# A change to a kernel

A Trainium2 kernel in raw Bass. Each change is traced through the code before it is run; then its result is given, and at the end why.

## The inputs

From the reference program:

~~~python
D_MODEL = 1024
BATCH = 1
SEQ = 512
DEPTH = 1
CHUNK = 64
N_META = 16
LEAD_PAD = 112
QBLOCK = 128
MIX_WIDTH = D_MODEL
RET_HEADS = 4
RET_DIM = MIX_WIDTH // 2 // RET_HEADS
DSA_HEADS = 8
DSA_OUT_DIM = MIX_WIDTH // 2 // DSA_HEADS
DSA_KV_DIM = 128
DSA_QK_DIM = DSA_KV_DIM
IDX_HEADS = 8
IDX_DIM = 64
DSA_TOPK_MAX = 256
ROPE_THETA = 10000.0
PEER_HEADS = 8
PEER_NKEYS = 128
PEER_N_EXPERTS = PEER_NKEYS * PEER_NKEYS
PEER_KEY_DIM = 256
PEER_TOPK = 16
PEER_BLOCK = 128
EPS = 1e-6
NEG = -1e30
SPLIT_SIZES = (RET_HEADS * RET_DIM,) * 4 + (DSA_HEADS * DSA_QK_DIM, DSA_KV_DIM, DSA_KV_DIM,
                                            IDX_HEADS * IDX_DIM, IDX_DIM, IDX_HEADS)
IN_WIDTH = sum(SPLIT_SIZES)
kernel_name = "hybrid_retention_dsa_peer_meta"
_drawn_inputs = setup_inputs
def setup_inputs(seed: int = 0) -> dict:
    key = jax.random.key(seed)
    ks = jax.random.split(key, 12)
    f32 = jnp.float32
    x = jax.random.normal(ks[0], (BATCH, SEQ, D_MODEL), f32)
    meta_tokens = jax.random.normal(ks[1], (N_META, D_MODEL), f32)
    norm_mix = 1.0 + 0.02 * jax.random.normal(ks[2], (DEPTH, D_MODEL), f32)
    w_in = jax.random.normal(ks[3], (DEPTH, D_MODEL, IN_WIDTH), f32) * D_MODEL ** -0.5
    w_uv = jax.random.normal(ks[4], (DEPTH, DSA_HEADS, DSA_KV_DIM, DSA_OUT_DIM), f32) * DSA_KV_DIM ** -0.5
    w_out = jax.random.normal(ks[5], (DEPTH, MIX_WIDTH, D_MODEL), f32) * MIX_WIDTH ** -0.5
    norm_ffn = 1.0 + 0.02 * jax.random.normal(ks[6], (DEPTH, D_MODEL), f32)
    peer_wq = jax.random.normal(ks[7], (DEPTH, D_MODEL, PEER_HEADS, PEER_KEY_DIM), f32) * D_MODEL ** -0.5
    peer_subkeys = jax.random.normal(ks[8], (DEPTH, PEER_HEADS, 2, PEER_NKEYS, PEER_KEY_DIM // 2), f32) * (PEER_KEY_DIM // 2) ** -0.5
    peer_u = jax.random.normal(ks[9], (DEPTH, PEER_N_EXPERTS, D_MODEL), f32) * D_MODEL ** -0.5
    peer_v = jax.random.normal(ks[10], (DEPTH, PEER_N_EXPERTS, D_MODEL), f32) * PEER_HEADS ** -0.5
    norm_final = 1.0 + 0.02 * jax.random.normal(ks[11], (D_MODEL,), f32)
    return {"x": x, "meta_tokens": meta_tokens, "norm_mix": norm_mix, "w_in": w_in,
            "w_uv": w_uv, "w_out": w_out, "norm_ffn": norm_ffn, "peer_wq": peer_wq,
            "peer_subkeys": peer_subkeys, "peer_u": peer_u, "peer_v": peer_v,
            "norm_final": norm_final}
def setup_inputs(seed=0):
    import zlib
    import numpy as np
    out = dict(_drawn_inputs(seed))
    spreads = {}
    factors = {}
    for name, (base, spread) in spreads.items():
        noise = np.random.default_rng([zlib.crc32(name.encode()), seed]).standard_normal(out[name].shape)
        drawn = base * np.exp(spread * noise) if base else spread * noise
        out[name] = __import__('jax').numpy.asarray(drawn.astype(out[name].dtype))
    for name, factor in factors.items():
        out[name] = (out[name] * factor).astype(out[name].dtype)
    return out
~~~

## The kernel

This version passes the check below. Parts that the changes do not touch are left out, as marked.

~~~python
from contextlib import ExitStack
import numpy as np
import concourse.bass as bass
from concourse import mybir
P = 128
D = 1024
KT = D // P
META = 16
FRAMES = 512
NB = FRAMES // P
ROWS = META + FRAMES
CHUNK = 64
# ... lines 13 to 16 left out
PEER_HEADS, NKEYS, PEER_TOPK = 8, 128, 16
# ... lines 18 to 25 left out
U32 = mybir.dt.uint32
ALU = mybir.AluOpType
ACT = mybir.ActivationFunctionType
AX = mybir.AxisListType
# ... lines 30 to 42 left out
MISC_W = 256 + IDX_DIM + IDX_HEADS
FIRST_SPLIT = 4
ROUND_COST = 150
# ... lines 46 to 58 stand in the diff
    out = {}
    for name, d in (("rope128", RET_DIM), ("rope64", IDX_DIM)):
        inv = (f(10000.0) ** (-np.arange(0, d // 2, dtype=f) * f(2.0) / f(d))).astype(f)
# ... lines 62 to 80 left out
    out["iota"] = np.tile(np.arange(P, dtype=f), (P, 1))
    return out
def program(nc, io):
    with ExitStack() as ctx:
        in_phase, lasting = [], []
        def sem(name):
            in_phase.append(nc.alloc_semaphore(name))
            return in_phase[-1]
        def lasting_sem(name):
            lasting.append(nc.alloc_semaphore(name))
            return lasting[-1]
# ... lines 92 to 95 left out
        def sb(name, shape, dt=F32, c=None, side=None):
            return (c or ctx).enter_context(nc.sbuf_tensor(name, shape, dt, side=side))
        def sb_high(name, shape, dt=F32, c=None):
            return sb(name, shape, dt, c, "right")
        ident = sb("ident", [P, P])
        iota = sb("iota", [P, P])
        psum = ctx.enter_context(nc.psum_tensor("psum", [P, 8, 512], F32))
# ... lines 103 to 111 stand in the diff
            with ExitStack() as c:
                st = dict(
                    rq_t=sb("rq_t", [P, RET_HEADS, FRAMES], c=c),
                    rk_t=sb("rk_t", [P, RET_HEADS, ROWS], c=c),
                    rv=sb("rv", [P, NB + 1, 512], c=c),
                    gate=sb("gate", [P, NB, 512], c=c),
# ... lines 118 to 122 left out
                with ExitStack() as c2:
                    hi = sb("h_hi", [P, KT, ROWS], F32R, c=c2)
                    lo = sb("h_lo", [P, KT, ROWS], F32R, c=c2)
                    ws = WeightStream(c2, "in", lasting_sem, sb)
# ... lines 127 to 133 left out
            h2 = mixed
            with ExitStack() as c:
                high = ExitStack()
# ... lines 137 to 163 stand in the diff
def normed_inputs(c, hi, lo, mixed, st, ws, **base):
    spare = st["gate"][0:META].rearrange("p b n -> p (b n)")
    norm_rows(c, mixed, (spare[:, 0:D], spare[:, D:2 * D]), base["io"]["norm_mix"], hi, lo, None, "mix", ws=ws,
              **base)
def norm_rows(c, xs, meta, g_dram, hi, lo, sums, name, nc, io, sem, sb, psum, ident, iota, ws=None, **_):
# ... lines 169 to 173 left out
    ss = sums if sums is not None else sb("ss_" + name, [P, nblk], c=c)
# ... lines 175 to 183 left out
    turned = sem("turned_" + name)
# ... lines 185 to 191 left out
    with nc.Block() as block:
        @block.sync
        def _(sp):
            if meta:
                sp.dma_start(ident[:], io["ident"]).then_inc(ident_in, 16)
                for b in range(NB):
                    sp.dma_start(xs[:, b], io["x"][b * P:(b + 1) * P, :]).then_inc(rows_in[b], 16)
                sp.dma_start(xm, io["meta_tokens"]).then_inc(rows_in[NB], 16)
# ... lines 200 to 203 left out
            if meta:
                sp.dma_start(iota[:], io["iota"]).then_inc(iota_in, 16)
# ... lines 206 to 212 left out
        def _(dve):
            if meta:
                nc.vector.memset(ss[:], 1.0).then_inc(ss_init, 1)
# ... lines 216 to 282 left out
class WeightStream:
    def __init__(self, c, name, sem, sb, ring=WRING):
        self.ring = ring
        self.raw = sb("raw_" + name, [P, RAWRING, 512], c=c)
        self.hi = sb("whi_" + name, [P, ring, 512], F32R, c=c)
        self.lo = sb("wlo_" + name, [P, ring, 512], F32R, c=c)
        self.loaded = [sem(f"w_loaded_{name}{i}") for i in range(RAWRING)]
        self.hi_done = sem("w_hi_" + name)
        self.lo_done = sem("w_lo_" + name)
        self.used = sem("w_used_" + name)
def load_unit(sp, ws, u, pieces):
    if u >= RAWRING:
        sp.wait_ge(ws.lo_done, u - RAWRING + 1)
    at = 0
    for src in pieces:
# ... lines 298 to 327 left out
def project(c, hi, lo, st, mixed, ws, nc, io, sem, sb, psum, ident, **_):
# ... lines 329 to 350 left out
    copied = sem("plain_copied")
    outs = []
    for ci, (name, _, meta) in enumerate(CHUNKS):
# ... lines 354 to 361 left out
    order = list(range(NB))[::-1]
# ... lines 363 to 374 left out
    rounds_at, done, at = [[] for _ in outs], 0, first_round
# ... lines 376 to 381 left out
    def rows(b):
        return META if b == NB else P
# ... lines 384 to 395 left out
    with nc.Block() as block:
# ... lines 397 to 455 left out
        def dve_rotate(dve, i):
            n = nrot[i]
            _, name, b = outs[i]
            r, bank = rows(b), psum[:, i % 4, :]
# ... lines 460 to 546 left out
        def _(act):
            def copy_turned(i):
# ... lines 549 to 551 left out
                bank = psum[:, 4 + n % 2, :]
# ... lines 553 to 565 left out
            def copy_plain(i):
                _, name, b = outs[i]
                wait_output(act, i)
                r, bank = rows(b), psum[:, i % 4, :]
# ... lines 570 to 617 left out
def mixing(c, st, mixed, nc, io, sem, sb, psum, ident, **_):
# ... lines 619 to 640 left out
    def keys(j):
# ... lines 642 to 672 left out
    with nc.Block() as block:
# ... lines 674 to 680 left out
        def _(pe):
# ... lines 682 to 689 left out
            def weigh(h):
                pe.wait_ge(decayed, (h + 1) * (NB + 1))
                for b in range(NB):
                    for j in range(b + 2):
                        m, at = (META if j == 0 else P), b * P - queries(j)
# ... lines 695 to 752 left out
        def _(dve):
# ... lines 754 to 771 left out
            def normalize(h):
                cols = slice(h * P, (h + 1) * P)
# ... lines 774 to 777 left out
                nc.vector.tensor_tensor(mixed[:, :, cols], mixed[:, :, cols], st["gate"][:, :, cols],
                                        ALU.mult)
# ... lines 780 to 850 left out
def output_projection(c, mixed, h2, m_hi, m_lo, ss, wq, ut, nc, io, sem, sb, psum, ident, **_):
# ... lines 852 to 854 left out
    turned = sem("m_turned")
# ... lines 856 to 862 left out
    with nc.Block() as block:
# ... lines 864 to 878 left out
        def _(pe):
# ... lines 880 to 885 left out
            for half in range(2):
                for b in range(NB):
                    n = half * NB + b
                    bank = 4 + n if n < 4 else n - 4
                    for k in range(KT):
# ... lines 891 to 897 left out
                        cols = slice(b * P, (b + 1) * P)
# ... lines 899 to 918 left out
        def _(dve):
# ... lines 920 to 927 left out
            for n in range(2 * NB):
                half, b = divmod(n, NB)
                dve.wait_ge(projected, n + 1)
                bank = 4 + n if n < 4 else n - 4
                cols = slice(half * 512, half * 512 + 512)
                nc.vector.tensor_tensor(h2[:, b, cols], psum[:, bank, :], x[:, b, cols], ALU.add).then_inc(added, 1)
class TileStream:
    def __init__(self, c, name, sem, sb, psum, banks):
        self.raw = sb("ts_raw_" + name, [P, 2, KT, P], c=c)
        self.hi = sb("ts_hi_" + name, [P, 2, KT, P], F32R, c=c)
        self.lo = sb("ts_lo_" + name, [P, 2, KT, P], F32R, c=c)
        self.bank = [psum[:, b, :] for b in banks]
        self.loaded = [sem(f"ts_loaded_{name}{i}") for i in range(2)]
        self.hi_done = sem("ts_hi_" + name)
        self.lo_done = sem("ts_lo_" + name)
        self.product_done = sem("ts_product_" + name)
        self.bank_read = sem("ts_bank_read_" + name)
    def load(self, sp, tiles, n, slot, e, first):
        if not first:
            sp.wait_ge(self.lo_done, n - 1)
        sp.dma_start(self.raw[:, slot], tiles[bass.ds(e, 1)].rearrange("o p k m -> p (o k) m")) \
            .then_inc(self.loaded[slot], 16)
    def split_hi(self, nc, act, n, slot, use, first):
        act.wait_ge(self.loaded[slot], use * 16)
        if not first:
            act.wait_ge(self.product_done, n - 1)
        nc.scalar.activation(self.hi[:, slot], self.raw[:, slot], ACT.Copy).then_inc(self.hi_done, 1)
    def split_lo(self, eng_ops, eng, n, slot):
        eng.wait_ge(self.hi_done, n + 1)
        eng_ops.tensor_tensor(self.lo[:, slot], self.raw[:, slot], self.hi[:, slot].bitcast(F32),
                              ALU.subtract).then_inc(self.lo_done, 1)
    def product(self, nc, pe, x_hi, x_lo, n, slot, first):
        pe.wait_ge(self.lo_done, n + 1)
        if not first:
            pe.wait_ge(self.bank_read, n - 1)
        for k in range(KT):
            last = three_pass(nc, self.bank[slot], self.hi[:, slot, k], self.lo[:, slot, k], x_hi[:, k], x_lo[:, k],
                              k == 0, k == KT - 1)
        last.then_inc(self.product_done, 1)
class UpTiles(TileStream):
    def __init__(self, c, name, sem, sb, psum, banks):
        super().__init__(c, name, sem, sb, psum, banks)
        self.out = sb("ut_out_" + name, [P, 2, FRAMES], c=c)
        self.stored = [sem(f"ut_stored_{name}{i}") for i in range(2)]
        self.sparse_stored = [sem(f"ut_sparse_stored_{name}{i}") for i in range(2)]
    def gelu(self, nc, act, n, slot):
        act.wait_ge(self.product_done, n + 1)
        if n >= 2:
            act.wait_ge(self.stored[slot], 16 * min(n // 2, (NKEYS - RESIDENT) // 2))
            act.wait_ge(self.sparse_stored[slot], 16 * (n // 2))
        nc.scalar.activation(self.out[:, slot], self.bank[slot], ACT.Gelu).then_inc(self.bank_read, 1)
    def store(self, sp, acts_d, acts_s, n, slot):
        sp.wait_ge(self.bank_read, n + 1)
# ... lines 981 to 987 stand in the diff
    STEPS = NG * NB
    K = PEER_TOPK
    sub_keys = sb("sub_keys", [P, SETS, NKEYS], c=c)
# ... lines 991 to 998 left out
    place = sb("place", [P, NB, PEER_HEADS, K], U32, c=c)
    place_half = sb("place_half", [P, 2, PEER_HEADS, K], U32, c=c)
    place_f = sb("place_f", [P, 2, PEER_HEADS, K], c=c)
# ... lines 1002 to 1012 stand in the diff
    step = sem("route_step")
    s_read = sem("s_read")
    cand_done = sem("cand_done")
    cand_read = sem("cand_read")
    centered = sem("centered")
    exped = sem("exped")
# ... lines 1019 to 1026 stand in the diff
    queries, ups, j, t = [], [], G, 0
    for n in range(STEPS):
        q = min(SETS - j, (1, 1, 2, 0)[n % NB])
# ... lines 1030 to 1034 left out
    with nc.Block() as block:
        @block.sync
        def _(sp):
            def load_q(j):
                wq.load(sp, io["peer_wq"], j, j % 2, j, j < 2)
# ... lines 1040 to 1046 stand in the diff
                for j in queries[n]:
                    if j + 2 < SETS:
# ... lines 1049 to 1054 stand in the diff
        def _(pe):
            def query(j):
                wq.product(nc, pe, x_hi, x_lo, j, j % 2, j < 2)
            def scores(n):
# ... lines 1059 to 1061 left out
                if b == 0:
                    pe.wait_ge(wq.bank_read, (g + 1) * G)
# ... lines 1064 to 1079 left out
                    query(j)
                for t in ups[n]:
                    up(t)
# ... lines 1083 to 1096 stand in the diff
                wq.split_hi(nc, act, j, j % 2, j // 2 + 1, j < 2)
            def copy_q(j):
                g, x = divmod(j, G)
                act.wait_ge(wq.product_done, j + 1)
                if g >= 2:
                    act.wait_ge(s_done, (g - 1) * NB)
                nc.scalar.activation(q_t[:, g % 2 * G + x], wq.bank[j % 2], ACT.Copy).then_inc(wq.bank_read, 1)
            def copy_scores(n):
# ... lines 1105 to 1107 left out
                nc.scalar.activation(s[:, n % 2].rearrange("p g m -> p (g m)"), psum[:, 2 + n % 4, :],
                                     ACT.Copy).then_inc(s_copied, 1)
            def split_u(t):
                ut.split_hi(nc, act, t, t % 2, t // 2 + 1, t < 2)
            def finish_up(t):
                ut.gelu(nc, act, t, t % 2)
                split_u(t + 2)
# ... lines 1115 to 1132 left out
            act.wait_ge(centered, NB)
            for b in range(NB):
                nc.scalar.activation(gates[:, b], gates[:, b], ACT.Exp).then_inc(exped, 1)
# ... lines 1136 to 1149 stand in the diff
                steps[0] += 1
                last.then_inc(step, 1)
                dve.wait_ge(step, steps[0])
# ... lines 1153 to 1174 left out
            def hits(b):
# ... lines 1176 to 1179 left out
                for t in range(2):
                    nc.vector.tensor_tensor(
                        hit[:, b % 2, t].rearrange("p h k j -> p (h k) j"),
# ... lines 1183 to 1205 stand in the diff
                top16(G, lambda x: s[:, n % 2, x], lambda x: work[:, x], lambda x: top_v[:, b, g * G + x],
                      lambda x: top_i[:, b, g * G + x], s_read)
                if n:
                    rank_candidates(n - 1)
            dve.wait_ge(ut.lo_done, sel_up)
# ... lines 1211 to 1213 left out
            dve.wait_ge(cand_read, STEPS)
            for b in range(NB):
                nc.vector.tensor_tensor(gates[:, b], best[:, b], best[:, b, :, 0:1].broadcast_to([P, PEER_HEADS, K]),
                                        ALU.subtract).then_inc(centered, 1)
# ... lines 1218 to 1226 left out
            settle(last)
            for b in range(1, NB):
                hits(b)
# ... lines 1230 to 1245 stand in the diff
                ut.split_lo(nc.gpsimd, pool, t, t % 2)
            for n in range(STEPS):
                g, b = divmod(n, NB)
# ... lines 1249 to 1263 left out
            for b in range(NB):
                for t in range(2):
                    pool.wait_ge(hit_done, 2 * b + t + 1)
# ... lines 1267 to 1336 stand in the diff
    c_hi_done = sem("c_hi_done")
    c_lo_done = sem("c_lo_done")
    down_done = sem("down_done")
    bank_done = sem("down_bank_done")
    row_in = [sem(f"sparse_row_in{i}") for i in range(GATHERED)]
    picked_in = [sem(f"sparse_act_in{i}") for i in range(2)]
    weighed = sem("sparse_weighed")
# ... lines 1344 to 1347 left out
    def rows_by(e):
        return min(SLOTS, max(0, e - FIRST_ROW) * SLOTS // (NKEYS - FIRST_ROW - RING))
    def kept_at(n):
        return n - FIRST_KEPT
# ... lines 1352 to 1388 stand in the diff
                dve.wait_ge(up_gate_in[k % 2], 16 * (k // 2 + 1))
# ... lines 1390 to 1396 stand in the diff
                nc.vector.tensor_tensor(dn.coef[:, e % 2], dn.act_in[:, i], dn.gate_in[:, i], ALU.mult).then_inc(coef_done, 1)
            def low(e):
# ... lines 1399 to 1411 stand in the diff
                into = acc[:, NB - 1] if j % 2 else dn.more[:]
                dve.wait_ge(row_in[r], 16 * (j // GATHERED + 1))
                if j >= 2:
# ... lines 1415 to 1433 stand in the diff
                    keep(n)
                if n >= LEAD and (n - LEAD) % 2:
                    low((n - LEAD) // 2)
            dve.wait_ge(ut.product_done, NKEYS)
            nc.vector.memset(dn.more[:], 0.0).then_inc(more_zero, 1)
# ... lines 1439 to 1447 left out
            dve.wait_ge(row_added, SLOTS)
            nc.vector.tensor_tensor(acc[:, NB - 1], acc[:, NB - 1], dn.more[:], ALU.add).then_inc(acc_done, 1)
            for n in range(OUTS):
                b, half = divmod(n, 2)
                cols = slice(half * 512, half * 512 + 512)
                dve.wait_ge(bank_done, n + 1)
# ... lines 1454 to 1471 stand in the diff
                    b, half = divmod(n, 2)
                    cols, dcols = slice(b * P, (b + 1) * P), slice(half * 512, half * 512 + 512)
                    last = three_pass(nc, psum[:, n, :], dn.c_hi[:, i, cols], dn.c_lo[:, i, cols],
                                      dn.v_hi[:, i, dcols], dn.v_lo[:, i, dcols], first, final)
                    if final:
# ... lines 1477 to 1495 stand in the diff
                for i in range(RING):
                    down(it * RING + i, i, False, False)
            for i in range(RING):
# ... lines 1499 to 1510 stand in the diff
                ut.gelu(nc, act, R + n, n % 2)
            def next_split(n):
                if n + 2 < TILES:
# ... lines 1514 to 1539 stand in the diff
                    split_down((n - LEAD) // 2)
            for e in range(EARLY, NKEYS):
                split_down(e)
            load_root_table(nc, sb, c, "down", ident)
            for at, b in enumerate([NB - 1] + list(range(DENSE_BLOCKS))):
                act.wait_ge(acc_done, 1 + 2 * at)
                nc.scalar.activation(dn.rows[:, 0], acc[:, b], ACT.Square,
                                     accum_out=ss[:, b:b + 1]).then_inc(squared, 1)
# ... lines 1548 to 1575 stand in the diff
                if n + 2 < TILES:
                    ut.load(sp, io["peer_u"], R + n + 2, n % 2, R + n + 2, False)
# ... lines 1578 to 1613 stand in the diff
            for i in range(2):
                pool.wait_ge(ut.sparse_stored[i], 16 * (NKEYS // 2))
            for j in range(BODY):
# ... lines 1617 to 1625 left out
def final_norm(c, h, ss, g, g_in, nc, io, sem, sb, **_):
# ... lines 1627 to 1633 left out
    with nc.Block() as block:
        @block.sync
        def _(sp):
            for b in range(NB):
                sp.wait_ge(scaled, b + 1)
                sp.dma_start(io["out"][b * P:(b + 1) * P, :], y[:, b]).then_inc(stored, 16)
            sp.wait_ge(stored, 16 * NB)
        @block.scalar
        def _(act):
            act.wait_ge(mean_done, 1)
            nc.scalar.activation(rstd[:], ss[:], ACT.Sqrt).then_inc(root, 1)
        @block.vector
        def _(dve):
            nc.vector.tensor_scalar(ss[:], ss[:], 1.0 / D, EPS, ALU.mult, ALU.add).then_inc(mean_done, 1)
            dve.wait_ge(root, 1)
            newton_rstd(nc, dve, sb, sem, c, "final", rstd[:], ss[:], rstd_done)
            dve.wait_ge(g_in, 16)
            for b in range(NB):
                nc.vector.scalar_tensor_tensor(out=y[:, b], in0=h[:, b], scalar=rstd[:, b:b + 1], in1=g[:],
                                               op0=ALU.mult, op1=ALU.mult).then_inc(scaled, 1)
# ... lines 1654 to 1671 left out
def kernel(**inputs):
# ... lines 1673 to 1676 left out
    io = {k: nc.dram_tensor("in_" + k, v.shape, F32, kind="ExternalInput").ap() for k, v in arrays.items()}
    io["out"] = nc.dram_tensor("out", (FRAMES, D), F32, kind="ExternalOutput").ap()
# ... lines 1679 to 1681 left out
~~~

## The check

Each version is built for the chip and then run in the instruction-level simulator with its race detector on. The run must end, and the outputs must be finite and agree with the reference within bounds. A version can fail by a data race, a semaphore race, a deadlock, NaN or inf, wrong values, a read of memory that it has not written, or a refusal by the build. The simulator fills memory that was never written with NaN and refuses most reads of bytes that still belong to an earlier tile.

## Change 1, to the kernel above

~~~diff
--- before.py
+++ after.py
@@ -46,13 +46,12 @@
 WRING = 16
 RAWRING = 4
 ROUTE_TILES = 24
-RESIDENT = 32
+RESIDENT = 16
 DENSE_BLOCKS = NB - 1
 DENSE = DENSE_BLOCKS * P
 SLOTS = PEER_HEADS * PEER_TOPK
-HALF_CHUNK = 64
-PIECES = 8
-GATE_STORES = DENSE // HALF_CHUNK * PIECES
+ZERO_COLS = 1536
+ZERO_STORES = P * DENSE // ZERO_COLS
 def tables():
     f = np.float32
     pos = np.concatenate([np.arange(META, ROWS), np.arange(META)]).astype(f)
@@ -103,9 +102,7 @@
         gates_d = nc.dram_tensor("gate_map", (NKEYS, P, DENSE), F32, kind="Internal").ap()
         acts_d = nc.dram_tensor("up_acts", (NKEYS - RESIDENT, P, DENSE), F32, kind="Internal").ap()
         acts_s = nc.dram_tensor("up_acts_sparse", (NKEYS, P, P), F32, kind="Internal").ap()
-        gates_stored = [lasting_sem(f"gates_stored{i}") for i in range(2)]
-        base = dict(nc=nc, io=io, sem=sem, sb=sb, psum=psum, ident=ident, iota=iota, gates_d=gates_d, acts_d=acts_d, acts_s=acts_s,
-                    gates_stored=gates_stored)
+        base = dict(nc=nc, io=io, sem=sem, sb=sb, psum=psum, ident=ident, iota=iota, gates_d=gates_d, acts_d=acts_d, acts_s=acts_s)
         with ExitStack() as rows_ctx:
             mixed = sb("mixed", [P, NB, D], c=rows_ctx)
             ss_final = sb("ss_final", [P, NB], c=rows_ctx)
@@ -137,27 +134,25 @@
                 x_hi = sb_high("x_hi", [P, KT, FRAMES], F32R, c=high)
                 x_lo = sb_high("x_lo", [P, KT, FRAMES], F32R, c=high)
                 ut = UpTiles(high, "u", lasting_sem, sb_high, psum, (6, 7))
-                sparse = dict(v_row=sb("sparse_v_row", [P, SLOTS], U32, c=c), act_at=sb("sparse_act_at", [P, SLOTS], U32, c=c),
-                              gate=sb("sparse_gate", [P, SLOTS], c=c))
-                with ExitStack() as c2:
-                    picks = [sb(n, [P, DENSE], c=c2) for n in ("i1_t", "i2_t", "g_t")]
-                    with ExitStack() as c3:
-                        wq = TileStream(c3, "wq", lasting_sem, sb, psum, (0, 1))
-                        ss = sb("ss_ffn", [P, NB], c=c3)
-                        with ExitStack() as c4:
-                            output_projection(c4, mixed, h2, x_hi, x_lo, ss, wq, ut, **base)
-                        with ExitStack() as c4:
-                            norm_rows(c4, h2, None, io["norm_ffn"], x_hi, x_lo, ss, "ffn", **base)
-                        with ExitStack() as c4:
-                            route(c4, x_hi, x_lo, *picks, sparse, wq, ut, **base)
-                    with ExitStack() as c3:
-                        gm = GateTiles(c3, sb)
+                places = dict(v_row=sb("v_row", [P, SLOTS], U32, c=c), act_at=sb("act_at", [P, SLOTS], U32, c=c),
+                              gate_at=sb("gate_at", [P, DENSE_BLOCKS, SLOTS], U32, c=c))
+                gates = sb("gates", [P, NB, PEER_HEADS, PEER_TOPK], c=c)
+                zeroed = lasting_sem("gates_zeroed")
+                with ExitStack() as c3:
+                    wq = TileStream(c3, "wq", lasting_sem, sb, psum, (0, 1))
+                    ss = sb("ss_ffn", [P, NB], c=c3)
+                    with ExitStack() as c4:
+                        output_projection(c4, mixed, h2, x_hi, x_lo, ss, wq, ut, **base)
+                    with ExitStack() as c4:
+                        norm_rows(c4, h2, None, io["norm_ffn"], x_hi, x_lo, ss, "ffn", **base)
+                    with ExitStack() as c4:
+                        route(c4, x_hi, x_lo, places, gates, zeroed, wq, ut, **base)
                 high.close()
                 g_final = sb_high("g_final", [P, D], c=c)
                 g_final_in = lasting_sem("g_final_in")
                 with ExitStack() as c2:
                     dn = DownTiles(c2, sb, sb_high)
-                    experts(c2, x_hi, x_lo, h2, *picks, sparse, ut, gm, dn, ss_final, g_final, g_final_in, **base)
+                    experts(c2, x_hi, x_lo, h2, places, gates, zeroed, ut, dn, ss_final, g_final, g_final_in, **base)
                 with ExitStack() as c2:
                     final_norm(c2, h2, ss_final, g_final, g_final_in, **base)
             nc.clear_and_free_semaphores(in_phase + lasting)
@@ -981,7 +976,7 @@
         if n < NKEYS - RESIDENT:
             sp.dma_start(acts_d[n], self.out[:, slot, 0:DENSE]).then_inc(self.stored[slot], 16)
         sp.dma_start(acts_s[n], self.out[:, slot, DENSE:FRAMES]).then_inc(self.sparse_stored[slot], 16)
-def route(c, x_hi, x_lo, i1_t, i2_t, g_t, sparse, wq, ut, nc, io, sem, sb, psum, ident, iota, acts_d, acts_s, **_):
+def route(c, x_hi, x_lo, places, gates, zeroed, wq, ut, nc, io, sem, sb, psum, ident, iota, gates_d, acts_d, acts_s, **_):
     G = 4
     SETS = 2 * PEER_HEADS
     NG = SETS // G
@@ -1002,11 +997,12 @@
     idx_f = sb("idx_f", [P, 2, PEER_HEADS, 2, K], c=c)
     hit = sb("hit", [P, 2, 2, PEER_HEADS, K, K], c=c)
     picked = sb("picked", [P, 2, 2, PEER_HEADS, K], c=c)
-    gates = sb("gates", [P, NB, PEER_HEADS, K], c=c)
+    zeros = sb("zeros", [P, ZERO_COLS], c=c)
     gsum = sb("gate_sum", [P, NB, PEER_HEADS], c=c)
-    act_row = sb("act_row", [P, SLOTS], c=c)
+    expert = sb("expert", [P, SLOTS], c=c)
     diag = sb("frame_diag", [P, P], c=c)
-    frame = sb("frame", [P, 1], c=c)
+    frame = sb("frame", [P, NB], c=c)
+    zeros_done = sem("zeros_done")
     keys_in = sem("keys_in")
     s_done = sem("s_done")
     s_copied = sem("s_copied")
@@ -1019,8 +1015,7 @@
     hit_done = sem("hit_done")
     mul_done = sem("mul_done")
     picked_done = sem("picked_done")
-    turned = sem("picked_turned")
-    copied = sem("picked_copied")
+    placed = sem("placed")
     steps = [0]
     SEL = 3
     sel_up = ROUTE_TILES - SEL * NB
@@ -1040,7 +1035,10 @@
             def next_up(t):
                 ut.load(sp, io["peer_u"], t + 2, t % 2, t + 2, False)
                 ut.store(sp, acts_d, acts_s, t, t % 2)
+            def store_zeros(x):
+                sp.dma_start(gates_d.rearrange("e p f -> e (p f)")[:, x * ZERO_COLS:(x + 1) * ZERO_COLS], zeros[:]).then_inc(zeroed, 16)
             sp.dma_start(sub_keys[:], io["sub_keys"]).then_inc(keys_in, 16)
+            sp.wait_ge(zeros_done, 1)
             for j in range(2, G + 2):
                 load_q(j)
             for n in range(STEPS):
@@ -1049,6 +1047,8 @@
                         load_q(j + 2)
                 for t in ups[n]:
                     next_up(t)
+                if n % 2 == 0 and n // 2 < ZERO_STORES:
+                    store_zeros(n // 2)
             for t in range(sel_up, ROUTE_TILES):
                 next_up(t)
         @block.tensor
@@ -1083,14 +1083,6 @@
             for b in range(NB):
                 for x in range(SEL):
                     up(sel_up + SEL * b + x)
-                if b >= DENSE_BLOCKS:
-                    continue
-                pe.wait_ge(picked_done, b + 1)
-                flat = "p h k -> p (h k)"
-                bank = psum[:, 2 + b % 4]
-                nc.tensor.transpose(bank[:, 0:P], picked[:, b % 2, 0].rearrange(flat), ident[:])
-                nc.tensor.transpose(bank[:, P:2 * P], picked[:, b % 2, 1].rearrange(flat), ident[:])
-                nc.tensor.transpose(bank[:, 2 * P:3 * P], gates[:, b].rearrange(flat), ident[:]).then_inc(turned, 1)
         @block.scalar
         def _(act):
             def split_q(j):
@@ -1136,14 +1128,6 @@
             for b in range(NB):
                 for x in range(SEL):
                     finish_up(sel_up + SEL * b + x)
-                if b >= DENSE_BLOCKS:
-                    continue
-                act.wait_ge(turned, b + 1)
-                cols = slice(b * P, (b + 1) * P)
-                bank = psum[:, 2 + b % 4, :]
-                nc.scalar.activation(i1_t[:, cols], bank[:, 0:P], ACT.Copy)
-                nc.scalar.activation(i2_t[:, cols], bank[:, P:2 * P], ACT.Copy)
-                nc.scalar.activation(g_t[:, cols], bank[:, 2 * P:3 * P], ACT.Copy).then_inc(copied, 1)
         @block.vector
         def _(dve):
             def settle(last):
@@ -1183,23 +1167,28 @@
                         place_f[:, t].rearrange("p h k -> p (h k)").unsqueeze(2).broadcast_to([P, PEER_HEADS * K, K]),
                         iota[:, 0:K].unsqueeze(1).broadcast_to([P, PEER_HEADS * K, K]), ALU.is_equal).then_inc(hit_done, 1)
             def sums(b):
-                if b >= 2:
-                    dve.wait_ge(turned, b - 1)
                 for t in range(2):
                     dve.wait_ge(mul_done, 2 * b + t + 1)
                     last = nc.vector.tensor_reduce(picked[:, b % 2, t], hit[:, b % 2, t], AX.X, ALU.add)
                 last.then_inc(picked_done, 1)
                 dve.wait_ge(picked_done, b + 1)
-            def sparse_places():
-                i1, i2 = (picked[:, (NB - 1) % 2, t].rearrange("p h k -> p (h k)") for t in range(2))
-                nc.vector.tensor_copy(sparse["gate"][:], gates[:, NB - 1].rearrange("p h k -> p (h k)"))
-                nc.vector.scalar_tensor_tensor(out=sparse["v_row"][:], in0=i1, scalar=float(NKEYS), in1=i2,
-                                               op0=ALU.mult, op1=ALU.add)
-                nc.vector.scalar_tensor_tensor(out=act_row[:], in0=i2, scalar=float(P), in1=i1,
-                                               op0=ALU.mult, op1=ALU.add)
-                settle(nc.vector.tensor_tensor(diag[:], ident[:], iota[:], ALU.mult))
-                settle(nc.vector.tensor_reduce(frame[:], diag[:], AX.X, ALU.add))
-                nc.vector.tensor_scalar(sparse["act_at"][:], act_row[:], float(P), frame[:, 0:1], ALU.mult, ALU.add)
+            def addresses(b):
+                i1, i2 = (picked[:, b % 2, t].rearrange("p h k -> p (h k)") for t in range(2))
+                if b >= DENSE_BLOCKS:
+                    nc.vector.scalar_tensor_tensor(out=places["v_row"][:], in0=i1, scalar=float(NKEYS), in1=i2,
+                                                   op0=ALU.mult, op1=ALU.add)
+                nc.vector.scalar_tensor_tensor(out=expert[:], in0=i2, scalar=float(P), in1=i1,
+                                               op0=ALU.mult, op1=ALU.add).then_inc(placed, 1)
+                dve.wait_ge(placed, b + 1)
+                if b < DENSE_BLOCKS:
+                    nc.vector.tensor_scalar(places["gate_at"][:, b], expert[:], float(DENSE), frame[:, b:b + 1],
+                                            ALU.mult, ALU.add)
+                else:
+                    nc.vector.tensor_scalar(places["act_at"][:], expert[:], float(P), frame[:, 0:1], ALU.mult, ALU.add)
+            settle(nc.vector.tensor_tensor(diag[:], ident[:], iota[:], ALU.mult))
+            settle(nc.vector.tensor_reduce(frame[:, 0:1], diag[:], AX.X, ALU.add))
+            for b in range(1, NB):
+                nc.vector.tensor_scalar(frame[:, b:b + 1], frame[:, 0:1], float(P * b), None, ALU.add)
             for n in range(STEPS):
                 g, b = divmod(n, NB)
                 dve.wait_ge(s_copied, n + 1)
@@ -1230,16 +1219,18 @@
                 for x in range(2, SEL + 1):
                     low_u(sel_up + SEL * (b - 1) + x)
                 sums(b - 1)
+                addresses(b - 1)
                 low_u(sel_up + SEL * b + 1)
             for x in range(2, SEL):
                 low_u(sel_up + SEL * (NB - 1) + x)
             sums(NB - 1)
             low_u(ROUTE_TILES)
-            sparse_places()
+            addresses(NB - 1)
         @block.gpsimd
         def _(pool):
             def low_q(j):
                 wq.split_lo(nc.gpsimd, pool, j, j % 2)
+            nc.gpsimd.memset(zeros[:], 0.0).then_inc(zeros_done, 1)
             for j in range(2, G + 1):
                 low_q(j)
             for t in ups[0][1:]:
@@ -1267,70 +1258,47 @@
                     nc.gpsimd.tensor_tensor(hit[:, b % 2, t], hit[:, b % 2, t],
                                             idx_f[:, b % 2, :, t].unsqueeze(2).broadcast_to([P, PEER_HEADS, K, K]),
                                             ALU.mult).then_inc(mul_done, 1)
-GATE_STEP, BANKROWS, PARTS = 16, 4, 3
-class GateTiles:
-    def __init__(self, c, sb):
-        self.stage = sb("gate_stage", [P, 2, NKEYS, HALF_CHUNK], c=c)
-        self.iota_b = sb("iota_b", [P, NKEYS], BF16, c=c)
-        self.g_b = sb("g_part_b", [P, PARTS, DENSE], BF16, c=c)
-        self.g_f = sb("g_part_f", [P, PARTS - 1, DENSE], c=c)
-        self.rest = sb("g_rest", [P, DENSE], c=c)
-        self.twice = sb("key_twice", [P, 2, DENSE, 2], BF16, c=c)
-        self.g_twice = sb("g_twice", [P, PARTS, DENSE, 2], BF16, c=c)
-        self.one1 = sb("one1", [P, 2, GATE_STEP, NKEYS], BF16, c=c)
-        self.one2 = sb("one2", [P, GATE_STEP, NKEYS], BF16, c=c)
-        self.val2 = sb("val2", [P, 2, PARTS, GATE_STEP, NKEYS], BF16, c=c)
 class DownTiles:
     RING = 4
+    RAW = 8
     GATHERED = 8
     def __init__(self, c, sb, sb_high):
         self.resident = sb("resident_coef", [P, RESIDENT, DENSE], c=c)
         self.up_gate = sb("up_gate", [P, 2, DENSE], c=c)
-        self.v_raw = sb("v_raw", [P, self.RING, D], c=c)
+        self.v_raw = sb("v_raw", [P, self.RAW, D], c=c)
         self.v_hi = sb("v_hi", [P, self.RING, D], F32R, c=c)
         self.v_lo = sb("v_lo", [P, self.RING, D], F32R, c=c)
         self.c_hi = sb("c_hi", [P, self.RING, DENSE], F32R, c=c)
         self.c_lo = sb("c_lo", [P, self.RING, DENSE], F32R, c=c)
         self.rows = sb_high("sparse_rows", [P, self.GATHERED, D], c=c)
-        self.act_in = sb_high("act_in", [P, self.RING, DENSE], c=c)
-        self.gate_in = sb_high("gate_in", [P, self.RING, DENSE], c=c)
+        self.act_in = sb_high("act_in", [P, self.RAW, DENSE], c=c)
+        self.gate_in = sb_high("gate_in", [P, self.RAW, DENSE], c=c)
         self.coef = sb_high("coef", [P, 2, DENSE], c=c)
         self.more = sb_high("sparse_more", [P, D], c=c)
         self.picked = sb_high("sparse_act", [P, SLOTS], c=c)
         self.weight = sb_high("sparse_weight", [P, SLOTS], c=c)
-def experts(c, x_hi, x_lo, acc, i1_t, i2_t, g_t, sparse, ut, gm, dn, ss, g_final, g_final_in, nc, io, sem, sb, psum, ident, iota, gates_d,
-            acts_d, acts_s, gates_stored, **_):
+def experts(c, x_hi, x_lo, acc, places, gates, zeroed, ut, dn, ss, g_final, g_final_in, nc, io, sem, sb, psum, ident, iota, gates_d,
+            acts_d, acts_s, **_):
     R = ROUTE_TILES
     TILES = NKEYS - R
     FIRST_KEPT = TILES - RESIDENT
-    STEP = GATE_STEP
-    PAIRS = NKEYS // 2
-    chunks = DENSE // HALF_CHUNK
-    STEPS = DENSE // STEP
-    inner = HALF_CHUNK // STEP
-    piece = NKEYS // PIECES
-    banks = STEP // BANKROWS
-    RING, GATHERED = dn.RING, dn.GATHERED
+    RING, RAW, GATHERED = dn.RING, dn.RAW, dn.GATHERED
     BODY = GATHERED
     FIRST_ROW = 10
     OUTS = 2 * DENSE_BLOCKS
     EARLY = RING
     LEAD = TILES - 2 * EARLY
-    assert STEPS % 2 == 0 and STEPS + PIECES < FIRST_KEPT and FIRST_KEPT < LEAD
+    assert FIRST_KEPT < LEAD
+    per_head = SLOTS // PEER_HEADS
     order = list(range(NKEYS - RESIDENT, NKEYS)) + list(range(NKEYS - RESIDENT))
     ndense = NB - DENSE_BLOCKS
     assert ndense == 1
-    g_split = sem("g_split")
-    spread = sem("twice_done")
-    one2_done = sem("one2_done")
-    hot_done = sem("one_hots_done")
-    mapped = sem("rows_mapped")
-    staged = sem("staged")
+    scattered = [sem(f"gates_scattered{b}") for b in range(DENSE_BLOCKS)]
     up_gate_in = [sem(f"up_gate_in{i}") for i in range(2)]
     kept = sem("coef_kept")
-    v_in = [sem(f"d_v_in{i}") for i in range(RING)]
-    act_in = [sem(f"d_act_in{i}") for i in range(RING)]
-    gate_in = [sem(f"d_gate_in{i}") for i in range(RING)]
+    v_in = [sem(f"d_v_in{i}") for i in range(RAW)]
+    act_in = [sem(f"d_act_in{i}") for i in range(RAW)]
+    gate_in = [sem(f"d_gate_in{i}") for i in range(RAW)]
     v_hi_done = sem("v_hi_done")
     v_lo_done = sem("v_lo_done")
     coef_done = sem("coef_done")
@@ -1352,37 +1320,6 @@
     with nc.Block() as block:
         @block.vector
         def _(dve):
-            def split_gates():
-                nc.vector.tensor_copy(gm.g_b[:, 0], g_t[:]).then_inc(g_split, 1)
-                dve.wait_ge(g_split, 1)
-                nc.vector.tensor_copy(gm.g_f[:, 0], gm.g_b[:, 0]).then_inc(g_split, 1)
-                dve.wait_ge(g_split, 2)
-                nc.vector.tensor_tensor(gm.rest[:], g_t[:], gm.g_f[:, 0], ALU.subtract).then_inc(g_split, 1)
-                dve.wait_ge(g_split, 3)
-                nc.vector.tensor_copy(gm.g_b[:, 1], gm.rest[:]).then_inc(g_split, 1)
-                dve.wait_ge(g_split, 4)
-                nc.vector.tensor_copy(gm.g_f[:, 1], gm.g_b[:, 1]).then_inc(g_split, 1)
-                dve.wait_ge(g_split, 5)
-                nc.vector.tensor_tensor(gm.g_b[:, 2], gm.rest[:], gm.g_f[:, 1], ALU.subtract).then_inc(g_split, 1)
-                dve.wait_ge(g_split, 6)
-            def one_hots(n, par):
-                tokens = slice(n * STEP, (n + 1) * STEP)
-                def pairs(tile):
-                    return tile.rearrange("p n (q t) -> p n q t", t=2)
-                def token(tile):
-                    return tile[:, tokens].unsqueeze(2).broadcast_to([P, STEP, PAIRS, 2])
-                if n:
-                    dve.wait_ge(hot_done, n)
-                keys = gm.iota_b[:].rearrange("p (q t) -> p q t", t=2).unsqueeze(1).broadcast_to([P, STEP, PAIRS, 2])
-                nc.vector.tensor_tensor(pairs(gm.one2[:]), keys, token(gm.twice[:, 1]), ALU.is_equal).then_inc(one2_done, 1)
-                if n >= 2:
-                    dve.wait_ge(mapped, (n - 1) * banks)
-                nc.vector.tensor_tensor(pairs(gm.one1[:, par]), keys, token(gm.twice[:, 0]), ALU.is_equal)
-                dve.wait_ge(one2_done, n + 1)
-                for x in range(PARTS):
-                    last = nc.vector.tensor_tensor(pairs(gm.val2[:, par, x]), pairs(gm.one2[:]), token(gm.g_twice[:, x]),
-                                                   ALU.mult)
-                last.then_inc(hot_done, 1)
             def keep(n):
                 k = kept_at(n)
                 dve.wait_ge(ut.bank_read, R + n + 1)
@@ -1390,7 +1327,7 @@
                 nc.vector.tensor_tensor(dn.resident[:, k], ut.out[:, n % 2, 0:DENSE], dn.up_gate[:, k % 2],
                                         ALU.mult).then_inc(kept, 1)
             def product(e):
-                i, use = e % RING, (e - RESIDENT) // RING + 1
+                i, use = e % RAW, (e - RESIDENT) // RAW + 1
                 dve.wait_ge(act_in[i], 16 * use)
                 dve.wait_ge(gate_in[i], 16 * use)
                 dve.wait_ge(c_lo_done, e - 1)
@@ -1399,13 +1336,14 @@
                 i = e % RING
                 raw_c = dn.resident[:, e] if e < RESIDENT else dn.coef[:, e % 2]
                 dve.wait_ge(v_hi_done, e + 1)
-                nc.vector.tensor_tensor(dn.v_lo[:, i], dn.v_raw[:, i], dn.v_hi[:, i].bitcast(F32), ALU.subtract).then_inc(v_lo_done, 1)
+                nc.vector.tensor_tensor(dn.v_lo[:, i], dn.v_raw[:, e % RAW], dn.v_hi[:, i].bitcast(F32), ALU.subtract).then_inc(v_lo_done, 1)
                 dve.wait_ge(c_hi_done, e + 1)
                 nc.vector.tensor_tensor(dn.c_lo[:, i], raw_c, dn.c_hi[:, i].bitcast(F32), ALU.subtract).then_inc(c_lo_done, 1)
             def weigh(body):
                 cols = slice(body * BODY, (body + 1) * BODY)
                 dve.wait_ge(picked_in[body % 2], 16 * BODY * (body // 2 + 1))
-                nc.vector.tensor_tensor(dn.weight[:, cols], dn.picked[:, cols], sparse["gate"][:, cols], ALU.mult).then_inc(weighed, 1)
+                nc.vector.tensor_tensor(dn.weight[:, cols], dn.picked[:, cols],
+                                        gates[:, NB - 1].rearrange("p h k -> p (h k)")[:, cols], ALU.mult).then_inc(weighed, 1)
                 dve.wait_ge(weighed, body + 1)
             def add_row(j):
                 r = j % GATHERED
@@ -1415,19 +1353,8 @@
                     dve.wait_ge(row_added, j - 1)
                 nc.vector.scalar_tensor_tensor(out=into, in0=dn.rows[:, r], scalar=dn.weight[:, j:j + 1], in1=into,
                                                op0=ALU.mult, op1=ALU.add).then_inc(row_added, 1)
-            nc.vector.tensor_copy(gm.iota_b[:], iota[:])
-            split_gates()
-            for x, src in enumerate((i1_t, i2_t)):
-                for t in range(2):
-                    nc.vector.tensor_copy(gm.twice[:, x, :, t], src[:]).then_inc(spread, 1)
-            for x in range(PARTS):
-                for t in range(2):
-                    nc.vector.tensor_copy(gm.g_twice[:, x, :, t], gm.g_b[:, x]).then_inc(spread, 1)
             ut.split_lo(nc.vector, dve, R + 1, 1)
-            dve.wait_ge(spread, 4 + 2 * PARTS)
             for n in range(TILES):
-                if n < STEPS:
-                    one_hots(n, n % 2)
                 if n + 2 < TILES:
                     ut.split_lo(nc.vector, dve, n + (R + 2), n % 2)
                 if n >= FIRST_KEPT:
@@ -1454,18 +1381,6 @@
                 nc.vector.tensor_tensor(acc[:, b, cols], psum[:, n, :], acc[:, b, cols], ALU.add).then_inc(acc_done, 1)
         @block.tensor
         def _(pe):
-            def rows(n, par, first):
-                pe.wait_ge(hot_done, n + 1)
-                for r in range(STEP):
-                    q, at = divmod(r, BANKROWS)
-                    if at == 0 and not first:
-                        pe.wait_ge(staged, n * banks - (banks - 1 - q))
-                    out = psum[:, q, at * P:(at + 1) * P]
-                    for x in range(PARTS):
-                        last = nc.tensor.matmul(out, gm.one1[:, par, r], gm.val2[:, par, x, r], start=x == 0,
-                                                stop=x == PARTS - 1)
-                    if at == BANKROWS - 1:
-                        last.then_inc(mapped, 1)
             def down(e, i, first, final):
                 pe.wait_ge(c_lo_done, e + 1)
                 for n in range(OUTS):
@@ -1477,19 +1392,9 @@
                         last.then_inc(bank_done, 1)
                 if not final:
                     last.then_inc(down_done, 1)
-            ut.product(nc, pe, x_hi, x_lo, R, 0, False)
-            for par in range(2):
-                ut.product(nc, pe, x_hi, x_lo, R + par + 1, 1 - par, False)
-                rows(par, par, par == 0)
-            with pe.Fori(1, STEPS // 2) as it:
+            with pe.Fori(0, TILES // 2) as it:
                 for par in range(2):
-                    ut.product(nc, pe, x_hi, x_lo, it * 2 + (R + par + 1), 1 - par, False)
-                    rows(it * 2 + par, par, False)
-            with pe.Fori(STEPS // 2, TILES // 2 - 1) as it:
-                for par in range(2):
-                    ut.product(nc, pe, x_hi, x_lo, it * 2 + (R + par + 1), 1 - par, False)
-            ut.product(nc, pe, x_hi, x_lo, R + TILES - 1, 1, False)
-            pe.wait_ge(staged, STEPS * banks)
+                    ut.product(nc, pe, x_hi, x_lo, it * 2 + (R + par), par, False)
             for i in range(RING):
                 down(i, i, i == 0, False)
             with pe.Fori(1, NKEYS // RING - 1) as it:
@@ -1499,12 +1404,6 @@
                 down(NKEYS - RING + i, i, False, i == RING - 1)
         @block.scalar
         def _(act):
-            def copy_rows(n, at, par):
-                for q in range(banks):
-                    act.wait_ge(mapped, n * banks + (q + 1))
-                    nc.scalar.activation(
-                        gm.stage[:, par, :, bass.ds(at + q * BANKROWS, BANKROWS)].rearrange("p i n -> p n i"),
-                        psum[:, q, :].rearrange("p (n i) -> p n i", i=NKEYS), ACT.Copy).then_inc(staged, 1)
             def finish_up(n):
                 if n >= FIRST_KEPT + 2:
                     act.wait_ge(kept, kept_at(n) - 1)
@@ -1514,26 +1413,17 @@
                     ut.split_hi(nc, act, R + n + 2, n % 2, (R + n) // 2 + 2, False)
             def split_down(e):
                 i = e % RING
-                act.wait_ge(v_in[i], 16 * (e // RING + 1))
+                act.wait_ge(v_in[e % RAW], 16 * (e // RAW + 1))
                 if e >= RING:
                     act.wait_ge(down_done, e - RING + 1)
-                nc.scalar.activation(dn.v_hi[:, i], dn.v_raw[:, i], ACT.Copy).then_inc(v_hi_done, 1)
+                nc.scalar.activation(dn.v_hi[:, i], dn.v_raw[:, e % RAW], ACT.Copy).then_inc(v_hi_done, 1)
                 if e < RESIDENT:
                     act.wait_ge(kept, e + 1)
                     nc.scalar.activation(dn.c_hi[:, i], dn.resident[:, e], ACT.Copy).then_inc(c_hi_done, 1)
                 else:
                     act.wait_ge(coef_done, e - RESIDENT + 1)
                     nc.scalar.activation(dn.c_hi[:, i], dn.coef[:, e % 2], ACT.Copy).then_inc(c_hi_done, 1)
-            finish_up(0)
-            next_split(0)
-            for n in range(STEPS):
-                ch = n // inner
-                finish_up(n + 1)
-                if n % inner == 0 and ch >= 2:
-                    act.wait_ge(gates_stored[ch % 2], 16 * PIECES * (ch // 2))
-                copy_rows(n, n % inner * STEP, ch % 2)
-                next_split(n + 1)
-            for n in range(STEPS + 1, TILES):
+            for n in range(TILES):
                 finish_up(n)
                 next_split(n)
                 if n >= LEAD and (n - LEAD) % 2 == 0:
@@ -1548,28 +1438,22 @@
                 act.wait_ge(squared, at + 1)
         @block.sync
         def _(sp):
-            def store_gates(ch, x):
-                if x == 0:
-                    sp.wait_ge(staged, (ch + 1) * inner * banks)
-                i2 = slice(x * piece, (x + 1) * piece)
-                sp.dma_start(gates_d[i2, :, ch * HALF_CHUNK:(ch + 1) * HALF_CHUNK].rearrange("i p n -> p i n"),
-                             gm.stage[:, ch % 2, i2]).then_inc(gates_stored[ch % 2], 16)
             def load_up_gate(n):
                 k = kept_at(n)
                 if k == 0:
-                    for i in range(2):
-                        sp.wait_ge(gates_stored[i], 16 * GATE_STORES // 2)
+                    for b in range(DENSE_BLOCKS):
+                        sp.wait_ge(scattered[b], 16 * SLOTS)
                 if k >= 2:
                     sp.wait_ge(kept, k - 1)
                 sp.dma_start(dn.up_gate[:, k % 2], gates_d[R + n]).then_inc(up_gate_in[k % 2], 16)
             def load_v(e):
-                if e >= RING:
-                    sp.wait_ge(v_lo_done, e - RING + 1)
-                sp.dma_start(dn.v_raw[:, e % RING], io["peer_v"][:, order[e]]).then_inc(v_in[e % RING], 16)
+                if e >= RAW:
+                    sp.wait_ge(v_lo_done, e - RAW + 1)
+                sp.dma_start(dn.v_raw[:, e % RAW], io["peer_v"][:, order[e]]).then_inc(v_in[e % RAW], 16)
             def load_coef(e):
-                i = e % RING
-                if e - RESIDENT >= RING:
-                    sp.wait_ge(coef_done, e - RESIDENT - RING + 1)
+                i = e % RAW
+                if e - RESIDENT >= RAW:
+                    sp.wait_ge(coef_done, e - RESIDENT - RAW + 1)
                 sp.dma_start(dn.act_in[:, i], acts_d[order[e]]).then_inc(act_in[i], 16)
                 sp.dma_start(dn.gate_in[:, i], gates_d[order[e]]).then_inc(gate_in[i], 16)
             for n in range(TILES):
@@ -1578,36 +1462,42 @@
                 if FIRST_KEPT <= n + 1 < TILES:
                     load_up_gate(n + 1)
                 if n == LEAD - 2:
-                    for e in range(RING):
+                    for e in range(RAW):
                         load_v(e)
-                if inner <= n < STEPS:
-                    ch, x = divmod(n - inner, inner)
-                    for y in range(PIECES // inner):
-                        store_gates(ch, x * (PIECES // inner) + y)
-                elif STEPS <= n < STEPS + PIECES:
-                    store_gates(chunks - 1, n - STEPS)
                 ut.store(sp, acts_d, acts_s, R + n, n % 2)
             sp.wait_ge(ut.product_done, NKEYS)
             sp.dma_start(g_final[:], io["norm_final"][0:1, :].broadcast_to([P, D])).then_inc(g_final_in, 16)
-            for e in range(RING, NKEYS):
+            for e in range(RAW, NKEYS):
                 load_v(e)
                 if e >= RESIDENT:
                     load_coef(e)
         @block.gpsimd
         def _(pool):
             v_rows = io["peer_v"].rearrange("a b d -> (a b) d")
-            places = acts_s.rearrange("e p f -> (e p f)").unsqueeze(1)
+            gate_cells = gates_d.rearrange("e p f -> (e p f)").unsqueeze(1)
+            act_cells = acts_s.rearrange("e p f -> (e p f)").unsqueeze(1)
             def gather_row(j):
                 r = j % GATHERED
                 if j >= GATHERED:
                     pool.wait_ge(row_added, j - GATHERED + 1)
                 nc.gpsimd.indirect_dma_start(
                     dn.rows[:, r], None, v_rows,
-                    bass.IndirectOffsetOnAxis(sparse["v_row"][:, j:j + 1], 0)).then_inc(row_in[r], 16)
+                    bass.IndirectOffsetOnAxis(places["v_row"][:, j:j + 1], 0)).then_inc(row_in[r], 16)
             def gather_act(j):
                 nc.gpsimd.indirect_dma_start(
-                    dn.picked[:, j:j + 1], None, places,
-                    bass.IndirectOffsetOnAxis(sparse["act_at"][:, j:j + 1], 0)).then_inc(picked_in[j // BODY % 2], 16)
+                    dn.picked[:, j:j + 1], None, act_cells,
+                    bass.IndirectOffsetOnAxis(places["act_at"][:, j:j + 1], 0)).then_inc(picked_in[j // BODY % 2], 16)
+            def scatter_gate(b, j):
+                nc.gpsimd.indirect_dma_start(
+                    gate_cells, bass.IndirectOffsetOnAxis(places["gate_at"][:, b, j:j + 1], 0),
+                    gates[:, b].rearrange("p h k -> p (h k)")[:, j:j + 1], None, compute_op=ALU.add).then_inc(scattered[b], 16)
+            pool.wait_ge(zeroed, 16 * ZERO_STORES)
+            for h in range(PEER_HEADS):
+                for b in range(DENSE_BLOCKS):
+                    if h:
+                        pool.wait_ge(scattered[b], 16 * per_head * h)
+                    for k in range(per_head):
+                        scatter_gate(b, h * per_head + k)
             pool.wait_ge(ut.product_done, NKEYS)
             for j in range(GATHERED // 2):
                 gather_row(j)
~~~

### Trace

1. Hunks in order.
- Constants: `RESIDENT` 32 to 16; `ZERO_COLS = 1536`; `ZERO_STORES = P * DENSE // ZERO_COLS`.
- `program`: `gates_stored` goes. `places` (with `gate_at`), `gates` and `zeroed` arrive, the picks and `GateTiles` go, and call signatures change.
- `route` buffers: `zeros`, `expert`, `frame` [P, NB], `zeros_done`, `placed`.
- `route` SP: `store_zeros`, a wait on `zeros_done`, and a store on even steps.
- `route` PE and ACT: the transposes into banks 2 to 5 and their copies go.
- `route` DVE: `addresses(b)` replaces `sparse_places`, and the `turned` wait goes.
- `route` Pool: the memset of `zeros`.
- `DownTiles`: `v_raw`, `act_in` and `gate_in` become 8 deep.
- `experts`: the one-hot map goes from DVE, PE, ACT and SP. Ring indices use `RAW`. Pool scatters gates into `gates_d` with an add.

2. Operands of the new DVE code. `frame[:, 0:1]` gets the partition number from `diag`, through two `settle` calls. Columns 1 to 3 add 128, 256 and 384. None of them is read before `addresses(1)`, long after later DVE instructions and `settle` waits. `expert` is i2 * 128 + i1, and `placed` reaches b + 1 before it is read. The cell is expert * 384 + p + 128b. Its largest value is 16383 * 384 + 383 = 6,291,455, below 2^24, so fp32 holds it exactly. The layout (e, p, f) of `gates_d` matches, with e = i2 and p = i1. The address arithmetic is right.

3. Does removal of `dve.wait_ge(turned, b - 1)` expose `picked`? The PE transposes that read it are gone. Its remaining printed readers are the DVE `addresses` calls. `sums(2)` overwrites slot 0 after `addresses(0)` was issued on the same engine, with `placed` >= 1 already awaited for the read by `expert`. `picked_done` keeps its increments and its DVE waits. Nobody is left waiting on `turned` or `copied`.

4. Zero source. Pool writes it with `nc.gpsimd.memset(zeros[:], 0.0).then_inc(zeros_done, 1)` as its first instruction. SP does `sp.wait_ge(zeros_done, 1)` before any of the queries' later loads. Pool's memset waits on nothing, so no cycle arises there. Its partitions and columns, [128, 1536] fp32, match a slice of the [128, 49152] view of `gates_d`.

5. How many zero stores cover the map, and how many are issued? `DENSE` = 3 * 128 = 384. `ZERO_STORES` = 128 * 384 // 1536 = 49152 // 1536 = 32. In `route`, `G = 4`, `SETS` = 16, `NG` = 4, and `STEPS = NG * NB` = 16. The loop does:
`if n % 2 == 0 and n // 2 < ZERO_STORES: store_zeros(n // 2)`.
- n = 0 stores x = 0.
- n = 1 stores nothing.
- n = 2 stores x = 1.
- n = 8 stores x = 4.
- n = 14 stores x = 7.
- n = 15 stores nothing.

That is 8 stores, columns 0 to 12287 of 49152. The second condition, n // 2 < 32, never bites. The tail of the SP function is `for t in range(sel_up, ROUTE_TILES): next_up(t)`, with no zero store.

6. Could another place supply the remaining 24? `zeroed` is a new name, so every line that touches it must be a plus line. Those are its allocation, its two passings, the one `then_inc(zeroed, 16)` in `store_zeros`, and one wait. `store_zeros` is local to SP's function and is called once per even n. One DMA with an increment of 16 adds 16 in all, whatever number of engines it uses, by the Trainium skill's DMA page. The final value is 8 * 16 = 128.

7. The wait in `experts` on Pool is:
`pool.wait_ge(zeroed, 16 * ZERO_STORES)`, that is 512.
It comes before every `scatter_gate`. With 128 as the highest value the semaphore can hold, Pool stops here on every schedule. `scattered[0..2]` stay at 0.

8. Who follows Pool into the stop? In `experts`, `TILES` = 128 - 24 = 104 and `FIRST_KEPT` = 88. SP runs its loads and stores for n = 0 to 86. At n = 87, n + 1 = 88 calls `load_up_gate(88)`, where k = 0 and `sp.wait_ge(scattered[b], 16 * SLOTS)` needs 2048. SP waits for ever. Then DVE in `keep(88)` has no `up_gate_in[0]`, and ACT and PE run dry soon after. The block cannot end.

9. Does anything fail sooner, at build or in `route`? Space in `route`: the printed growth is `zeros` 6144 and `gate_at` 1536, against 4608 of picks and 512 of sparse gate removed, net about 2.5 KiB. Its total cannot be formed, because lines 991 to 998 are left out. In `experts` the low side of `DownTiles` is 24576 + 3072 + 32768 + 16384 + 16384 + 6144 + 6144 = 105,472 bytes. The high side with `g_final` is 4096 + 32768 + 12288 + 12288 + 3072 + 4096 + 512 + 512 = 69,632. The lasting tensors printed are about 22,000. The sum, about 197,000, is clear of about 212,800.

10. PE now starts with `Fori(0, TILES // 2)` and product n = R + 2it + par, slot par. The first trip needs `lo_done` >= 25, supplied by `low_u(ROUTE_TILES)` in `route`. The second product needs 26, from `ut.split_lo(nc.vector, dve, R + 1, 1)`. The last is tile 127, slot 1. This order agrees with ACT's plain loop, so the up products proceed as far as step 8 says.

11. Overlays of the high side. If right-side tensors stack downward in allocation order, `x_hi` to `ut.lo` fill 57,344 bytes and `ut.out` the next 4096. `gate_in` now ends at 61,440, so its first slots lie over `ut.out`. Are the last sparse stores ordered before `load_coef(17)` and `load_coef(18)`? SP waits only on `v_lo_done` and `product_done`, and `sparse_stored` is awaited by Pool. That looks like a possible race, and the Trainium skill's DMA page does not let issue order alone finish an earlier transfer. It sits after `load_up_gate(88)`, so SP never reaches it here.

12. In-flight zero stores past the end of `route` read `zeros`, whose space `DownTiles` may take. The loads into `up_gate` wait behind `scattered`, and `v_raw` is first loaded at n = `LEAD - 2` = 94, beyond the stop. `keep` cannot write `resident` either. No printed writer reaches those bytes.

13. Weighing. The shortfall of 8 stores against 32 is certain on every schedule and closed by no printed line. The overlay of `ut.out` is a possible race, but later and unreachable. A build refusal over space is unlikely. The forecast is a hang: Pool waits for `zeroed` to reach 512 while it stays at 128.

Verdict before the run: it deadlocks (chance of passing: 2 in 100).

### Result

The version deadlocked.

~~~text
DeadlockException: Deadlock detected!
simulate(): machine quiescent with 6 timeline(s) still parked — deadlock:
  The program has branches, so an instruction said to be still to come may never run.
  Core 0: PL is stuck at I-11457 (RegisterMove, just before kernel.py:1491): gates_zeroed (Sem117) is 128 and must be >= 512. Everything found on this core that adds to it has run; SP I-4612 (DMACopy, kernel.py:1039) is the last in program order.
  Core 0: ACT is stuck at I-9576 (EventSemaphore, just before kernel.py:949): ts_loaded_u0 (Sem107) is 912 and must be >= 928. SP I-10787 (DMACopy, kernel.py:943) would add 16, but comes 4 instructions after I-10781, where SP is stuck; 6 more instructions would add to it.
  Core 0: SP is stuck at I-10781 (EventSemaphore, just before kernel.py:1448): gates_scattered0 (Sem167) is 0 and must be >= 2048. PL I-11458 (DMACopy, kernel.py:1491) would add 16, but comes 1 instruction after I-11457, where PL is stuck; 127 more instructions would add to it.
  Core 0: PE is stuck at I-8650 (RegisterAlu, just before kernel.py:275): ts_lo_u (Sem110) is 114 and must be >= 115. DVE I-7155 (TensorTensor, kernel.py:952) would add 1, but DVE is stuck at it; 13 more instructions would add to it.
  Core 0: DVE is stuck at I-7155 (TensorTensor, kernel.py:952): ts_hi_u (Sem109) is 114 and must be >= 115. ACT I-9577 (Activation, kernel.py:949) would add 1, but comes 1 instruction after I-9576, where ACT is stuck; 13 more instructions would add to it.
~~~

## Trying a fix

Steps 5 to 7 found it: `gates_zeroed` is 128, from 8 stores, against 512, from `ZERO_STORES` = 32; SP's `gates_scattered0` and the rest follow. Two stores in each of 16 steps supply all 32. Step 11's overlay, now reachable, needs `sparse_stored` awaited on SP.

~~~diff
--- before.py
+++ after.py
@@ -1048,6 +1048,6 @@
                 for t in ups[n]:
                     next_up(t)
-                if n % 2 == 0 and n // 2 < ZERO_STORES:
-                    store_zeros(n // 2)
+                for x in range(2 * n, min(2 * n + 2, ZERO_STORES)):
+                    store_zeros(x)
             for t in range(sel_up, ROUTE_TILES):
                 next_up(t)
@@ -1468,4 +1468,6 @@
             sp.wait_ge(ut.product_done, NKEYS)
             sp.dma_start(g_final[:], io["norm_final"][0:1, :].broadcast_to([P, D])).then_inc(g_final_in, 16)
+            for i in range(2):
+                sp.wait_ge(ut.sparse_stored[i], 16 * (NKEYS // 2))
             for e in range(RAW, NKEYS):
                 load_v(e)
~~~

Slices x = 0 to 31 cover 32 * 1536 = 49152 columns and bring `zeroed` to 512, so the scatters can start. Both `sparse_stored` semaphores reach 16 * 64 = 1024 from stores that SP issued earlier, so the new wait cannot close a cycle; it orders the `ut.out` reads before `gate_in` loads. No space is added. The risk is in code not yet run: the accumulating scatters, the deeper rings and left-out lines. A pass is likely. Chance of passing: 82 in 100.

The patched version passed the check.

The run confirms that 32 zero stores let the program finish with values in bounds; it was not run on a chip. The patch cures the fault and adds order beyond it: loads from e = 8 on now wait for the last sparse stores, which gives up an overlap. "Step 11's overlay, now reachable, needs `sparse_stored` awaited on SP" is too strong: the need is not proven.

## Why change 1 failed

The rule is in the code: a wait passes only if the increments issued can reach its value. Before the change no zero fill existed. The gate stores covered the map, and their count agreed with their waits: `GATE_STORES` = 384 // 64 * 8 = 48, and SP issued 40 at n = 4 to 23 and 8 at n = 24 to 31.

By the code a chip would hang on the same count (not run); the Trainium skill's page on debugging hangs names unsatisfiable semaphore waits as a cause.

The trace in hindsight. The forecast of the trace was right. Steps 5 to 7 decided it.

False in step 1: "the transposes into banks 2 to 5". With `if b >= DENSE_BLOCKS: continue`, b runs 0 to 2, so `2 + b % 4` gives banks 2 to 4.

False in step 8: "DVE in `keep(88)` has no `up_gate_in[0]`". At n = 88 `split_lo` for tile 88 + 26 = 114 comes first, and the message stops DVE there.

The result confirms the stops of Pool and SP. Step 11 rested on a guess about right-side stacking. The patched version puts a wait on `sparse_stored` before those loads, so its pass neither shows nor refutes that race. Within one ring a later packet's write does come after an earlier packet's read, but nothing is ordered across engines. Step 9 formed no space total for `route`, because lines are left out; the build did not refuse the version.

To carry over. When a change spreads a fixed number of DMA stores over an existing loop and a later wait expects all of them, count the trips on which the store is really issued and compare count times increment with the awaited value.
